# A change to a kernel

A Trainium2 kernel in raw Bass. Each change is traced through the code before it is run; then its result is given, and at the end why.

## The inputs

From the reference program:

~~~python
D_MODEL = 1024
BATCH = 1
SEQ = 2048
DEPTH = 2
CHUNK = 64
D_MIX = D_MODEL
N_GROUPS = 4
GROUP_W = D_MIX // N_GROUPS
HEAD_DIM = 64
N_HEADS_G = GROUP_W // HEAD_DIM
FOX_BLOCK = 128
SWA_WINDOW = 128
SWA_CHUNKS = SWA_WINDOW // CHUNK
SWA_KV_HEADS = 2
KV_W = SWA_KV_HEADS * HEAD_DIM
RWKV_LORA = 64
RWKV_PRE = 3 * GROUP_W + 2 * RWKV_LORA
CONV_WIDTH = 3
ROPE_THETA = 10000.0
EPS = 1e-6
RWKV_LN_EPS = 64e-5
IN_COLS = (GROUP_W, GROUP_W, GROUP_W, N_HEADS_G, GROUP_W,
           RWKV_PRE, GROUP_W,
           GROUP_W, KV_W, KV_W, GROUP_W,
           GROUP_W, GROUP_W, GROUP_W, GROUP_W)
D_IN = 3 * GROUP_W + N_HEADS_G + GROUP_W + RWKV_PRE + GROUP_W + GROUP_W + 2 * KV_W + GROUP_W + 4 * GROUP_W
kernel_name = "hybrid_fox_rwkv7_swa_shortconv_trunk"
_drawn_inputs = setup_inputs
def setup_inputs(seed: int = 0) -> dict:
    key = jax.random.key(seed)
    ks = jax.random.split(key, 24)
    f32 = jnp.float32
    L = DEPTH
    def nrm(k, shape, scale):
        return jax.random.normal(k, shape, f32) * scale
    return {
        "x": nrm(ks[0], (BATCH, SEQ, D_MODEL), 1.0),
        "norm_g": 1.0 + nrm(ks[1], (L, D_MODEL), 0.02),
        "w_in": nrm(ks[2], (L, D_MODEL, D_IN), D_MODEL ** -0.5),
        "fox_b_f": 2.0 + nrm(ks[3], (L, N_HEADS_G), 0.5),
        "fox_q_norm": 1.0 + nrm(ks[4], (L, HEAD_DIM), 0.02),
        "fox_k_norm": 1.0 + nrm(ks[5], (L, HEAD_DIM), 0.02),
        "rwkv_mu": jax.random.uniform(ks[6], (L, RWKV_PRE), f32),
        "rwkv_w0": -3.0 + nrm(ks[7], (L, GROUP_W), 0.5),
        "rwkv_w_up": nrm(ks[8], (L, RWKV_LORA, GROUP_W), 0.1 * RWKV_LORA ** -0.5),
        "rwkv_a0": nrm(ks[9], (L, GROUP_W), 0.1),
        "rwkv_a_up": nrm(ks[10], (L, RWKV_LORA, GROUP_W), 0.5 * RWKV_LORA ** -0.5),
        "rwkv_k_k": 0.85 + nrm(ks[11], (L, GROUP_W), 0.05),
        "rwkv_k_a": 1.0 + nrm(ks[12], (L, GROUP_W), 0.05),
        "rwkv_r_k": nrm(ks[13], (L, N_HEADS_G, HEAD_DIM), 0.1),
        "rwkv_ln_g": 1.0 + nrm(ks[14], (L, GROUP_W), 0.02),
        "rwkv_ln_b": nrm(ks[15], (L, GROUP_W), 0.02),
        "swa_sinks": nrm(ks[16], (L, N_HEADS_G), 0.5),
        "swa_q_norm": 1.0 + nrm(ks[17], (L, HEAD_DIM), 0.02),
        "swa_k_norm": 1.0 + nrm(ks[18], (L, HEAD_DIM), 0.02),
        "conv_w": nrm(ks[19], (L, CONV_WIDTH, GROUP_W), CONV_WIDTH ** -0.5),
        "w_out": nrm(ks[20], (L, D_MIX, D_MODEL), D_MIX ** -0.5),
    }
def setup_inputs(seed=0):
    import zlib
    import numpy as np
    out = dict(_drawn_inputs(seed))
    spreads = {}
    factors = {'fox_q_norm': 8.0,
     'fox_k_norm': 8.0,
     'rwkv_w_up': 8.0,
     'rwkv_a0': 3.029,
     'rwkv_k_k': 4.39,
     'rwkv_ln_g': 7.222,
     'rwkv_ln_b': 6.724,
     'swa_sinks': 8.0,
     'swa_q_norm': 8.0,
     'swa_k_norm': 8.0}
    for name, (base, spread) in spreads.items():
        noise = np.random.default_rng([zlib.crc32(name.encode()), seed]).standard_normal(out[name].shape)
        drawn = base * np.exp(spread * noise) if base else spread * noise
        out[name] = __import__('jax').numpy.asarray(drawn.astype(out[name].dtype))
    for name, factor in factors.items():
        out[name] = (out[name] * factor).astype(out[name].dtype)
    return out
~~~

## The kernel

This version passes the check below. Parts that the changes do not touch are left out, as marked.

~~~python
import concourse.bass as bass
from concourse import mybir
from contextlib import ExitStack
import numpy as np
F32 = mybir.dt.float32
F32R = mybir.dt.float32r
BF16 = mybir.dt.bfloat16
ALU = mybir.AluOpType
ACT = mybir.ActivationFunctionType
AX = mybir.AxisListType
L, T, DM = 2, 2048, 1024
GW, HD, NH = 256, 64, 4
DIN = 3972
KC = DM // 128
TB = 512
NB = T // TB
# ... lines 17 to 48 left out
class Projector:
    def __init__(self, P, nc, l, w_in, h_hi, h_lo, projT):
        self.sems = P.sems
        self.nc, self.wl, self.h_hi, self.h_lo, self.projT = nc, lay(w_in, l), h_hi, h_lo, projT
        self.raw = P.sb("raw", [128, KC, 128])
        self.w_hi = [P.sb(f"w_hi{q}", [128, KC, 128], F32R) for q in range(2)]
        self.w_lo = [P.sb(f"w_lo{q}", [128, KC, 128], F32R) for q in range(2)]
        self.stage = [P.sb(f"stage{q}", [128, TB]) for q in range(2)]
        self.acc = [P.ps(f"acc{q}", [128, TB]) for q in range(2)]
        self.raw_in, self.raw_free, self.whi_rdy = P.sem("raw_in"), P.sem("raw_free"), P.sem("whi_rdy")
        self.w_rdy, self.w_free, self.acc_rdy, self.acc_free, self.stage_rdy, self.stage_st = (
            [P.sem(f"{n}{q}") for q in range(2)] for n in ("w_rdy", "w_free", "acc_rdy", "acc_free", "stage_rdy", "stage_st"))
    def act_start(self, act, first=0):
        act.sem_inc(self.raw_free, 1)
        act.sem_inc(self.w_free[first], 1)
# ... lines 64 to 70 left out
    def act_split(self, act, q, m=128):
# ... lines 72 to 75 left out
        self.nc.scalar.activation(self.w_hi[q][:, :, 0:m], self.raw[:, :, 0:m], ACT.Copy).then_inc(self.whi_rdy, 1)
    def pool_weights(self, pool, q, m=128, G=None):
        pool.wait_ge(self.whi_rdy, 1)
        pool.sem_inc(self.whi_rdy, -1)
        (G or self.nc.gpsimd).tensor_tensor(self.w_lo[q][:, :, 0:m], self.raw[:, :, 0:m], self.w_hi[q][:, :, 0:m].bitcast(F32), ALU.subtract).then_inc(self.w_rdy[q], 1)
        pool.drain().then_inc(self.raw_free, 1)
    def pe_tile(self, pe, q, m=128, par=None, frees=0):
# ... lines 83 to 85 left out
        for b in range(NB):
# ... lines 87 to 89 left out
            cols, acc = slice(b * TB, (b + 1) * TB), self.acc[e][0:m, :]
            for k in range(KC):
# ... lines 92 to 97 left out
                ins = M(acc, self.w_lo[q][:, k, 0:m], self.h_hi[:, k, cols], start=False, stop=(k == KC - 1))
                if k == KC - 1:
# ... lines 100 to 109 left out
    def sp_store(self, sp, r, b, m=128, par=None):
# ... lines 111 to 113 left out
        sp.dma_start(self.projT[bass.ds(r, m), PAD + b * TB:PAD + (b + 1) * TB], self.stage[e][0:m, :]).then_inc(self.stage_st[e], 16)
def phase_project(nc, l, x, par, consts, projT, h_hi, h_lo, J):
    with ExitStack() as ctx:
        P = Phase(nc, ctx, f"pj{l}")
        two = range(2)
        pars, ident = P.sb("pars", [128, NPAR]), P.sb("ident", [128, 128])
        NX, NG, BT = 4, 3, TB // 128
        xb = [P.sb(f"xb{q}", [128, DM]) for q in range(NX)]
        hg = [P.sb(f"hg{q}", [128, KC, 128]) for q in range(NG)]
# ... lines 123 to 126 left out
        pt = [P.ps(f"pt{q}", [128, KC, 128]) for q in two]
# ... lines 128 to 226 left out
        def _(pe):
            pe.wait_ge(s["c_in"], 16)
            def turn(t):
# ... lines 230 to 232 left out
                for k in range(KC):
# ... lines 234 to 238 left out
            for b in range(NB):
# ... lines 240 to 242 left out
                for i in range(BT):
                    if b + 1 < NB:
                        turn(BT * (b + 1) + i)
                    for _ in range(KC if i < 3 else 3 * KC):
# ... lines 247 to 254 left out
        def _(v):
# ... lines 256 to 259 left out
            gain = pars[:, C_NG:C_NG + KC].rearrange("p (k o) -> p k o", o=1).to_broadcast([128, KC, 128])
# ... lines 261 to 290 left out
assert {sum(n for _, n in plan) for plan in (PREP_FILL, PREP_FIRST, SCAN_FILL, SCAN_FIRST)} == {3 * KC * NB}
def units_done(plan, stage):
    unit, before = 3 * KC, 0
# ... lines 294 to 297 left out
def phase_rwkv_prep(nc, l, projT, par, lora, consts, rw, pend, J):
    with ExitStack() as ctx:
        P = Phase(nc, ctx, f"rp{l}")
        two = range(2)
# ... lines 302 to 314 left out
        names = ("c_in", "half_rdy", "xs_rdy", "v_rdy", "v_st", "th_rdy", "lora_rdy", "t_rdy", "cum_rdy", "exp_rdy", "sqk_rdy", "ssk_rdy", "mx_rdy", "nrm_rdy", "rk_rdy", "bs_rdy", "out_rdy", "out_st", "pend_st")
# ... lines 316 to 325 left out
        def _(sp):
# ... lines 327 to 333 left out
            def body(i, q, row, follows):
                if 0 < i < NU - 1:
                    load(i + 1, 1 - q)
                sp.wait_ge(s["v_rdy"], 1)
                sp.sem_inc(s["v_rdy"], -1)
# ... lines 339 to 359 left out
        def _(v):
# ... lines 361 to 367 left out
            def body(i, q, row, follows):
# ... lines 369 to 379 left out
                ins.then_inc(s["v_rdy"], 1)
# ... lines 381 to 385 left out
                v.wait_ge(s["t_rdy"], 1)
                v.sem_inc(s["t_rdy"], -1)
# ... lines 388 to 422 left out
        def _(act):
# ... lines 424 to 429 left out
            def body(i, q, row, follows):
# ... lines 431 to 433 left out
                A(th, xs[0:64, 6, :], ACT.Tanh).then_inc(s["th_rdy"], 1)
# ... lines 435 to 441 left out
                ins.then_inc(s["t_rdy"], 1)
# ... lines 443 to 462 left out
        def _(pe):
            M = nc.tensor.matmul
            def body(i, q, row, follows):
# ... lines 466 to 472 left out
                pe.wait_ge(s["th_rdy"], 1)
                pe.sem_inc(s["th_rdy"], -1)
# ... lines 475 to 493 left out
def phase_rwkv_scan(nc, l, rw, pend, par, consts, masks, rope, fa, qk, mixT, projT, J):
    with ExitStack() as ctx:
        P = Phase(nc, ctx, f"rs{l}")
        two = range(2)
# ... lines 498 to 509 left out
        E = P.sb("E", [128, 2, NH, 64])
# ... lines 511 to 550 left out
        def each(v, *shape):
            return v.rearrange("p (o q c) -> p o q c", o=1, q=1).to_broadcast(list(shape))
# ... lines 553 to 567 left out
        def load_chunks(eng, t, e, first):
            for n, buf in ((0, cr[e][:, :, 0, :]), (1, cr[e][:, :, 1, :]), (2, bt[:]), (3, kt[:]))[first:first + 2]:
# ... lines 570 to 573 left out
        def _(sp):
# ... lines 575 to 588 left out
            def store_norm(u):
# ... lines 590 to 593 left out
                else:
                    for part, buf in ((0, qh[plain.index(u) % 2][:].bitcast(F32)), (1, qx[e][:])):
                        row = (r // 2 * 2 + part) * GW + r % 2 * 128
# ... lines 597 to 665 left out
            sp.dma_start(fa.rearrange("(h k) (n c) -> h k n c", k=4, c=128)[:, 2], consts[0:NH, 128:256].rearrange("h (n c) -> h n c", n=1).to_broadcast([NH, T // 128, 128])).then_inc(s["f_one"], 16)
# ... lines 667 to 677 left out
            for q in range(3):
                sp.wait_ge(q_st[q], max(n for u, n in enumerate(stores) if u % 3 == q))
# ... lines 680 to 682 left out
        def _(pool):
# ... lines 684 to 724 left out
            for buf, c, n in ((gain, 0, 2), (gain, 4, 2), (gainp, 0, 2)):
                G.tensor_scalar(buf[:, c:c + n], buf[:, c:c + n], HD ** -0.5, None, ALU.mult)
# ... lines 727 to 863 left out
        def _(v):
# ... lines 865 to 868 left out
            for e in two:
                V.tensor_copy(cr[e][:, :, 2, :], eye.rearrange("p (o t) -> p o t", o=1).to_broadcast([128, NH, 64]))
# ... lines 871 to 875 left out
            def body(t, row, e):
# ... lines 877 to 907 left out
                V.tensor_tensor_scan(fc, one[:].to_broadcast([NH, GB]), ff, carry[:], ALU.mult, ALU.add)
# ... lines 909 to 912 left out
                for c, k, m in ((0, 2, "s_m"), (1, 1, "s2_m")):
                    o = half[1 - c]
                    take(v, s[m])
                    ins = V.tensor_tensor(heads(S[o]), pair(k, 0)[o], heads(pe_all[o, :, bass.ds(t * 2 + c, 1)].to_broadcast([64, NH, 64])), ALU.mult)
# ... lines 917 to 922 left out
                V.scalar_tensor_tensor(yc[:], ym[:].to_broadcast([128, NH, 64]), -1.0 / HD, yt[:], ALU.mult, ALU.add)
# ... lines 924 to 928 left out
                V.tensor_scalar(yv[:], yv[:], 1.0 / HD, LN_EPS, ALU.mult, ALU.add)
                v.drain().then_inc(s["yv_d"], 1)
                take(v, s["yr_a"])
                V.tensor_tensor(yq[:], yc[:], yv[:].to_broadcast([128, NH, 64]), ALU.mult)
# ... lines 933 to 935 left out
        def _(act):
# ... lines 937 to 953 left out
            def factor(t, i):
                if (t, i) in unit:
# ... lines 956 to 958 left out
                    A(f, bk[:, 3, UB:2 * UB], ACT.Ln, bias=eps[:], scale=1.0 / HD)
# ... lines 960 to 1027 left out
class Early:
    GC, PIECES = 4, 5
    def __init__(self, P, l, projT, par, w_out):
        two = range(2)
        self.B = B = self.GC * CH
        self.projT, self.par, self.w, self.sems = projT, lay(par, l), lay(w_out, l), P.sems
        self.wo_hi, self.wo_lo = P.sb("wo_hi", [128, KC, DM], F32R), P.sb("wo_lo", [128, KC, DM], F32R)
        self.rows, self.vs0 = P.sb("rows", [128, 5, 2 * TB]), P.sb("vs0", [128, NT, 128])
        self.conv, self.yo = P.sb("conv", [128, 2, B]), P.sb("yo", [128, 2, TB])
# ... lines 1037 to 1045 left out
        self.g = piece(KC * B).rearrange("p (k t) -> p k t", k=KC)
        self.pars = piece(NPAR)
        at = 2 * B + 2 * (PAD + B)
        self.q1 = flat[:, at:at + 2 * B].rearrange("p (q t) -> p q t", q=2)
        self.k1, self.v1 = (flat[:, at + 2 * B + i * (PAD + B):at + 2 * B + (i + 1) * (PAD + B)] for i in two)
        self.raw = [self.vs0[:].rearrange("p j c -> p (j c)")[:, DM * i:DM * (i + 1)] for i in two]
        self.th = self.vs0[:].rearrange("p j c -> p (j c)").rearrange("p (k t) -> p k t", k=KC)
        self.y0 = self.raw[0].rearrange("p (k t) -> p k t", k=4)
        self.bv0 = self.raw[1][:, 0:2 * B].rearrange("p (k t) -> p k t", k=2)
        self.a_in, self.g_in, self.cv_in = ([P.sem(f"{n}{e}") for e in two] for n in ("a_in", "g_in", "cv_in"))
        self.p_in, self.w_in = P.sem("p_in"), [P.sem(f"w_in{c}") for c in range(KC)]
        self.conv_done, self.y0_in, self.bv0_in, self.yo_st = P.sem("conv_done"), P.sem("y0_in"), P.sem("bv0_in"), [P.sem(f"yo_st{b}") for b in two]
    def block(self, n):
        return T // self.B - 1 - n
    def load_attention(self, sp, n, q, k, v):
        B, e, half, projT = self.B, n % 2, [slice(0, 64), slice(64, 128)], self.projT
        n = self.block(n)
        sp.dma_start(k, projT[R_SK:R_SK + 128, n * B:n * B + PAD + B]).then_inc(self.a_in[e], 16)
        for h in range(2):
            sp.dma_start(q[half[h]], projT[R_SQ + 128 * h:R_SQ + 128 * h + 128, PAD + n * B:PAD + (n + 1) * B].rearrange("(q c) t -> c q t", c=64)).then_inc(self.a_in[e], 16)
        sp.dma_start(v, projT[R_SV:R_SV + 128, n * B:n * B + PAD + B]).then_inc(self.a_in[e], 16)
    def load_gates(self, sp, n, cv, g):
        B, e, half, projT = self.B, n % 2, [slice(0, 64), slice(64, 128)], self.projT
        n = self.block(n)
        for i, r in enumerate((R_CB, R_CC, R_CX)):
            sp.dma_start(cv[:, i], projT[r:r + GW, n * B + PAD - 2:(n + 1) * B + PAD].rearrange("(k p) t -> p k t", p=128)).then_inc(self.cv_in[e], 16)
        for i, r in ((0, R_FG), (2, R_RG), (6, R_CG)):
            sp.dma_start(g[:, i:i + 2, :], projT[r:r + GW, PAD + n * B:PAD + (n + 1) * B].rearrange("(k p) t -> p k t", p=128)).then_inc(self.g_in[e], 16)
        for h in range(2):
            sp.dma_start(g[half[h], 4:6, :], projT[R_SG + 128 * h:R_SG + 128 * h + 128, PAD + n * B:PAD + (n + 1) * B].rearrange("(q c) t -> c q t", c=64)).then_inc(self.g_in[e], 16)
    def load_weights(self, sp, c):
        if c in (4, 5):
            for h in range(2):
                r = 2 * GW + 128 * h + 64 * (c - 4)
                sp.dma_start(self.raw[c % 2][64 * h:64 * h + 64, :], self.w[r:r + 64, :]).then_inc(self.w_in[c], 16)
        else:
            sp.dma_start(self.raw[c % 2], self.w[c * 128:(c + 1) * 128, :]).then_inc(self.w_in[c], 16)
    def convolution(self, v, V):
        cv, y, pars, B, two = self.cv, self.conv, self.pars, self.B, range(2)
        v.wait_ge(self.cv_in[0], 48)
        v.wait_ge(self.p_in, 16)
        for p in two:
            V.tensor_tensor(cv[:, 1, p], cv[:, 1, p], cv[:, 2, p], ALU.mult)
            yield
        v.drain()
        for p in two:
            V.tensor_scalar(y[:, p, :], cv[:, 1, p, 2:B + 2], pars[:, C_CW + 4 + p:C_CW + 5 + p], None, ALU.mult)
        yield
        for w in (1, 0):
            v.drain()
            for p in two:
                V.scalar_tensor_tensor(y[:, p, :], cv[:, 1, p, w:B + w], pars[:, C_CW + 2 * w + p:C_CW + 2 * w + p + 1], y[:, p, :], ALU.mult, ALU.add)
                yield
        v.drain()
        V.tensor_tensor(y[:], y[:], cv[:, 0, :, 2:B + 2], ALU.mult).then_inc(self.conv_done, 1)
        yield
    def load_values(self, sp, mixT, rw, c):
        tok = slice(self.block(0) * self.B, (self.block(0) + 1) * self.B)
        if c == 0:
            sp.dma_start(self.y0, mixT[0:512, tok].rearrange("(k p) t -> p k t", p=128)).then_inc(self.y0_in, 16)
        else:
            sp.dma_start(self.bv0, rw[5 * GW:6 * GW, tok].rearrange("(k p) t -> p k t", p=128)).then_inc(self.bv0_in, 16)
def phase_fox(nc, l, projT, fa, qk, consts, mixT, rw, E):
    with ExitStack() as ctx:
        P = Phase(nc, ctx, f"fx{l}")
        two = range(2)
        NQ, QT = T // TB, TB // 128
        NR = 2 * NQ
        KX = HD + 3
        ident, cm = E.ident, P.sb("cm", [128, 128])
        identb, cmb = E.identb, P.sb("cmb", [128, 128], BF16)
        ones = P.sb("ones", [128, HD])
        rows = E.rows[:].rearrange("p k (e t) -> p k e t", e=2)
        rv = rows[:, 4]
        high, low = (w[:].rearrange("p k c -> p (k c)") for w in (E.wo_hi, E.wo_lo))
        Q1, K1 = ([[high[:, (i + h) * T:(i + h + 1) * T] for h in two], [P.sb(f"{n}1{h}", [128, T], F32R) for h in two]] for n, i in (("qa", 0), ("ka", 2)))
        Q2, K2 = ([[low[:, (i + h) * T:(i + h + 1) * T] for h in two], [P.sb(f"{n}1{h}", [128, T], F32R) for h in two]] for n, i in (("qb", 0), ("kb", 2)))
        vs = [E.vs0, P.sb("vs1", [128, NT, 128])]
        NP = 4
        prob = [P.sb(f"prob{q}", [128, 2, TB]) for q in range(NP)]
        sumd, sump = ([P.sb(f"{n}{e}", [128, 2, TB]) for e in two] for n in ("sumd", "sump"))
        nm = [P.sb(f"nm{p}", [128, 2, NT, NQ]) for p in two]
# ... lines 1128 to 1139 stand in the diff
        block = ctx.enter_context(nc.Block())
        rounds = [(0, Q) for Q in range(NQ)] + [(1, NQ - 1 - Q) for Q in range(NQ)]
        blocks = [min(R + 1, NQ) if R < NQ else 2 * NQ for R in range(NR)]
        stat = [[(t, c) for t in range(QT * Q, QT * Q + QT) for c in range(Q + 1)] for Q in range(NQ)]
        keys = [QT * Q + QT for Q in range(NQ)]
        def width(t, c):
            return min(TB, (t + 1) * 128 - c * TB)
        def plan():
            beside = []
            splits = {R: [("v", B, 0) for B in bs] for R, bs in ((0, (0, 1)), (1, (2,)), (2, (3, 4)), (3, (5, 6, 7)))}
            for R in range(NR):
                n, todo = len(stat[rounds[R][1]]), splits.get(R, [])
                for i in range(n):
                    if todo and i >= n - (2 if R else 1) * len(todo):
                        beside.append(todo.pop(0))
                    beside.append(("s", R, i))
                beside.append(("x", R, 0))
            turns, order, done, ns, nm = [], [], 0, 0, 0
            total = sum(len(stat[Q]) for p, Q in rounds)
            start = [sum(keys[Q] for p, Q in rounds[:R]) for R in range(NR)]
            due = [sum(len(stat[Q]) for p, Q in rounds[:R + 1]) for R in range(NR)]
            def ahead(goal):
                nonlocal done, ns
                while done < len(beside) and (ns < goal or beside[done][0] == "x"):
                    if beside[done][0] == "x" and turns:
                        order.append(turns.pop(0)[1])
                    order.append(beside[done])
                    ns += beside[done][0] == "s"
                    if beside[done][0] == "x":
                        r = beside[done][1]
                        turns.append((min(nm + 4, max(nm, start[r] - 1)), ("l", r, 0)))
                    done += 1
            def turned(now):
                while turns and turns[0][0] <= now:
                    order.append(turns.pop(0)[1])
            ahead(len(stat[0]))
            turned(1)
            ahead(len(stat[0]) + 3)
            for R in range(NR):
                for j in range(keys[rounds[R][1]]):
                    turned(nm)
                    order.append(("m", R, j))
                    nm += 1
                    if R > 0 and j == 0:
                        order.append(("o", R - 1, 0))
                    if R > 0 and j == 2:
                        order.append(("u", R - 1, 0))
                    goal = 0
                    for r in range(1, NR):
                        if nm + 4 >= start[r - 1]:
                            goal = due[r - 1] + (due[r] - due[r - 1]) * min(1, (nm + 4 - start[r - 1]) / (start[r] - start[r - 1]))
                    goal = int(goal)
                    ahead(min(total, goal))
            return order + [("o", NR - 1, 0), ("u", NR - 1, 0)]
        order = plan()
        lt_n = {}
        for k, R, x in order:
            if k in "lvu":
                lt_n[k, R] = len(lt_n) + 1
        tiles = [(R, j) for R in range(NR) for j in range(keys[rounds[R][1]])]
        last = [sum(keys[Q] for p, Q in rounds[:R + 1]) for R in range(NR)]
        def by_pool(n):
# ... lines 1202 to 1208 stand in the diff
        def _(sp):
            def store(R):
                p, Q = rounds[R]
                sp.wait_ge(s["yo_rdy"], R + 1)
                sp.dma_start(mixT[2 * p * HD:2 * p * HD + 128, Q * TB:(Q + 1) * TB], yo[:, R % 2]).then_inc(yo_st[R % 2], 16)
            def places(R):
                p, b = R // NQ, R % NQ
                return p, slice(b * TB, (b + 1) * TB), [slice((2 * p + h) * HD, (2 * p + h + 1) * HD) for h in two]
            qh, ql, kh, kl = (qk[n * GW:(n + 1) * GW] for n in range(4))
            def load_high(R):
                p, cols, rows_of = places(R)
                for h in two:
                    sp.dma_start(Q2[p][h][0:HD, cols].bitcast(F32), qh[rows_of[h], cols]).then_inc(a_in[R], 16)
# ... lines 1222 to 1228 stand in the diff
                p, cols, rows_of = places(R)
                for h in two:
                    for buf, lo, hi in ((Q1[p][h], ql, qh), (K1[p][h], kh, kl)):
                        sp.dma_start(buf[0:HD, cols].bitcast(F32), lo[rows_of[h], cols]).then_inc(b_in[R], 16)
                        sp.dma_start(buf[HD:128, cols].bitcast(F32), hi[rows_of[h], cols]).then_inc(b_in[R], 16)
            def load_values(R):
                p, b = R // NQ, R % NQ
                if R > 1:
                    sp.wait_ge(s["lt_rdy"], lt_n["v", R - 2])
# ... lines 1238 to 1245 stand in the diff
            def weights(c):
                if c > 1:
                    sp.wait_ge(s["wlo_rdy"], c - 1)
                E.load_weights(sp, c)
            for R in range(1, NR):
                if R == NQ:
                    sp.wait_ge(s["lt_rdy"], max(lt_n["v", NR - 2], lt_n["v", NR - 1]))
                    E.load_gates(sp, 0, E.cv, E.g)
                    sp.dma_start(E.pars, E.par).then_inc(E.p_in, 16)
                    E.load_attention(sp, 0, E.q, E.k, E.v)
                    sp.wait_ge(s["gate_d"], 2)
                    for c in range(3):
                        weights(c)
                store(R)
                if R == NQ:
                    for c in range(3, KC):
                        weights(c)
                if R == NQ + 1:
                    sp.wait_ge(yo_st[0], 16 * 3)
                    sp.wait_ge(yo_st[1], 16 * 2)
                    sp.wait_ge(E.conv_done, 1)
                    E.load_attention(sp, 1, E.q1, E.k1, E.v1)
                    for c in two:
                        sp.wait_ge(s["wlo_rdy"], KC - 1 + c)
                        E.load_values(sp, mixT, rw, c)
        @block.gpsimd
        def _(pool):
            G = nc.gpsimd
            G.memset(ones[:], 1.0)
            G.memset(LS[:], 1.0)
            pool.drain()
            G.memset(fill[HD:128], 0.0)
            pool.drain()
            G.memset(fill[HD:HD + 2, 0:1], 1.0)
            pool.drain()
            def filled(part, c, p, a, n):
# ... lines 1282 to 1289 stand in the diff
            filled(Q2, 0, 1, 0, T)
            nt = 0
            for k, R, x in order:
                p, Q = divmod(R, NQ) if k == "v" else rounds[R]
                if k == "m":
                    if by_pool(nt):
                        lo = max(0, x - QT * Q) * 128
                        pool.wait_ge(s["p_rdy"], 2 * (nt + 1))
                        pool.drain()
                        if x == 1:
                            if R > 2:
                                pool.wait_ge(s["lt_rdy"], lt_n["u", R - 2])
                            G.tensor_copy(sump[R % 2][:], prob[nt % NP][:]).then_inc(s["add_p"], 1)
                        else:
                            G.tensor_tensor(sump[R % 2][:, :, lo:TB], sump[R % 2][:, :, lo:TB], prob[nt % NP][:, :, lo:TB], ALU.add).then_inc(s["add_p"], 1)
                    if nt in LOWER:
                        c = LOWER[nt]
                        pool.wait_ge(s["whi_rdy"], c + 1)
                        G.tensor_tensor(E.wo_lo[:, c, :], E.raw[c % 2], E.wo_hi[:, c, :].bitcast(F32), ALU.subtract).then_inc(s["wlo_rdy"], 1)
                    nt += 1
        @block.tensor
        def _(pe):
            M, Tr = nc.tensor.matmul, nc.tensor.transpose
            pe.wait_ge(s["c_in"], 32)
            pe.wait_ge(s["c_rdy"], 1)
            ns = nt = 0
            late = None
            def values(R, j, i):
                p, Q = rounds[R]
                lo = max(0, j - QT * Q) * 128
                pe.wait_ge(s["p_rdy"], 2 * (i + 1))
                if j == 0 and R > 0:
                    pe.wait_ge(s["o_free"], R)
                for h in two:
                    ins = M(O[64 * h:64 * h + 64, lo:TB], vs[p][:, j, 64 * h:64 * h + 64], prob[i % NP][:, h, lo:TB], start=(j == 0), stop=(j == keys[Q] - 1))
                ins.then_inc(s["pv_done"], 1)
            for k, R, x in order:
                p, Q = divmod(R, NQ) if k == "v" else rounds[R]
                if k == "v":
                    pe.wait_ge(v_in[R % 2], 16 * (R // 2 + 1))
                    if lt_n[k, R] > 1:
                        pe.wait_ge(s["lt_free"], lt_n[k, R] - 1)
                    for j in range(QT):
                        ins = Tr(LT[:, j * 128:(j + 1) * 128], rv[:, R % 2, j * 128:(j + 1) * 128], ident[:])
                    ins.then_inc(s["lt_rdy"], 1)
                if k == "s":
# ... lines 1336 to 1342 stand in the diff
                        pe.wait_ge(s["m_rdy"], ns - 1)
                    for h in two:
                        ins = M(SS[ns % 2][:, h, 0:w], Q2[p][h][:, t * 128:(t + 1) * 128], K2[p][h][:, c * TB:c * TB + w], start=True, stop=(c < Q))
                        if c == Q:
                            ins = M(SS[ns % 2][:, h, w - 128:w], identb[:], cmb[:], start=False, stop=True)
                    ins.then_inc(s["s_rdy"], 1)
                    ns += 1
                if k == "l":
                    pe.wait_ge(s["x_rdy"], R + 1)
                    pe.wait_ge(s["lt_free"], lt_n[k, R] - 1)
                    for j in range(QT):
                        ins = Tr(LT[0:KX, j * 128:(j + 1) * 128], LS[:, j, :], ident[:])
                    ins.then_inc(s["lt_rdy"], 1)
                if k == "m":
                    lo = max(0, x - QT * Q) * 128
                    diag = x >= QT * Q
                    if x == 0:
                        for b in range(blocks[R]):
                            pe.wait_ge(b_in[b], 128)
                        pe.wait_ge(s["l_rdy"], R + 1)
                        pe.wait_ge(s["v_rdy"], blocks[R])
                    for h in two:
                        if nt > 0:
                            pe.wait_ge(s["p_rdy"], 2 * nt - 1 + h)
                        o, a, b = ST[h][:, lo:TB], slice(x * 128, (x + 1) * 128), slice(Q * TB + lo, (Q + 1) * TB)
                        M(o, K1[p][h][:, a], Q1[p][h][:, b], start=True, stop=False)
                        ins = M(o, K2[p][h][:, a], Q2[p][h][:, b], start=False, stop=not diag)
                        if diag:
                            ins = M(ST[h][:, lo:lo + 128], cmb[:], identb[:], start=False, stop=True)
                        ins.then_inc(s["t_rdy"], 1)
                    if late is not None:
                        values(*late)
                    late = (R, x, nt)
                    nt += 1
                if k == "o" and R == NR - 1:
                    values(*late)
                if k == "u":
                    n = last[R] - 1
                    pe.wait_ge(s["add_d"], adds_d[n])
                    if Q > 0:
                        pe.wait_ge(s["add_p"], adds_p[n])
                    pe.wait_ge(s["lt_free"], lt_n[k, R] - 1)
                    for h in two:
                        ins = M(LT[64 * h:64 * h + 64, :], ones[:], sumd[R % 2][:, h, :], start=True, stop=(Q == 0))
                    if Q > 0:
                        for h in two:
                            ins = M(LT[64 * h:64 * h + 64, :], ones[:], sump[R % 2][:, h, :], start=False, stop=True)
                    ins.then_inc(s["lt_rdy"], 1)
# ... lines 1391 to 1396 stand in the diff
            v.drain().then_inc(s["c_rdy"], 1)
            ns = nt = 0
            late = None
            steps = E.convolution(v, V)
            def add(R, j, i):
                if by_pool(i):
                    return
                Q = rounds[R][1]
                lo = max(0, j - QT * Q) * 128
                v.wait_ge(s["p_rdy"], 2 * (i + 1))
                if j == 0:
                    if R > 1:
                        v.wait_ge(s["lt_rdy"], lt_n["u", R - 2])
                    V.tensor_copy(sumd[R % 2][:], prob[i % NP][:]).then_inc(s["add_d"], 1)
                else:
                    v.drain()
                    V.tensor_tensor(sumd[R % 2][:, :, lo:TB], sumd[R % 2][:, :, lo:TB], prob[i % NP][:, :, lo:TB], ALU.add).then_inc(s["add_d"], 1)
            for k, R, x in order:
                p, Q = divmod(R, NQ) if k == "v" else rounds[R]
                if k == "v":
                    v.wait_ge(s["lt_rdy"], lt_n[k, R])
                    V.tensor_copy(vs[p][:, QT * Q:QT * Q + QT, :], LT[:].rearrange("p (j c) -> p j c", j=QT)).then_inc(s["lt_free"], 1)
                    v.drain().then_inc(s["v_rdy"], 1)
                if k == "s":
                    t, c = stat[Q][x]
                    v.wait_ge(s["s_rdy"], ns + 1)
                    V.tensor_reduce(nm[p][:, :, t, c:c + 1], SS[ns % 2][:, :, 0:width(t, c)], AX.X, ALU.max, negate=True).then_inc(s["m_rdy"], 1)
                    ns += 1
                if k == "x":
                    if R > 0:
                        v.wait_ge(s["lt_rdy"], lt_n["l", R - 1])
                    v.drain()
                    for h in two:
                        a = (HD + 2, HD // 2 + 2)[h]
                        ins = V.tensor_reduce(LS[:, :, a:a + 1].rearrange("p t o -> p (t o)"), nm[p][:, h, QT * Q:QT * Q + QT, 0:Q + 1], AX.X, ALU.min)
                    ins.then_inc(s["x_rdy"], 1)
                if k == "m":
                    if late is not None:
                        add(*late)
                    if nt in CONV:
                        next(steps, None)
                    if nt in GATE:
                        i = 4 * GATE[nt]
                        v.wait_ge(s["th_rdy"], 1)
                        V.scalar_tensor_tensor(E.g[:, i:i + 4, :], E.th[:, i:i + 4, :], 1.0, E.g[:, i:i + 4, :], ALU.add, ALU.mult).then_inc(s["gate_d"], 1)
                    late = (R, x, nt)
                    nt += 1
                if k == "o":
                    if R == NR - 1:
                        add(*late)
                if k == "u":
                    if R == NR - 1:
                        v.wait_ge(E.y0_in, 16)
                        v.wait_ge(s["b_rdy"], 1)
                        for p in two:
                            V.scalar_tensor_tensor(E.y0[:, 2 + p, :], E.y0[:, 2 + p, :], E.pars[:, C_LG + p:C_LG + p + 1], E.bv0[:, p, :], ALU.mult, ALU.add)
                        v.drain()
                        for c, out_ in ((0, E.y0[:, 0:2]), (2, E.y0[:, 2:4]), (6, E.conv[:])):
                            V.scalar_tensor_tensor(out_, E.g[:, c:c + 2, :], 0.5, out_, ALU.mult, ALU.mult)
                    v.wait_ge(s["rl_rdy"], R + 1)
                    v.wait_ge(s["o_free"], R + 1)
                    V.tensor_tensor(yo[:, R % 2], yo[:, R % 2], rl[:], ALU.mult).then_inc(s["rl_free"], 1)
                    v.drain().then_inc(s["yo_rdy"], 1)
        @block.scalar
        def _(act):
            A = nc.scalar.activation
            act.dma_start(ident[:], consts[:, 0:128]).then_inc(s["c_in"], 16)
            act.dma_start(cm[:], consts[:, 1024:1152]).then_inc(s["c_in"], 16)
            nc.scalar.preload_act_table_set("natural_log_exp_and_others")
            nt = 0
            late = None
            def inverse(R):
                act.wait_ge(s["lt_rdy"], lt_n["u", R])
                if R > 0:
                    act.wait_ge(s["rl_free"], R)
                A(rl[:], LT[:], ACT.Ln).then_inc(s["lt_free"], 1)
                act.drain()
                A(rl[:], rl[:], ACT.Exp, scale=-1.0).then_inc(s["rl_rdy"], 1)
            for k, R, x in order:
                p, Q = divmod(R, NQ) if k == "v" else rounds[R]
                c = slice(Q * TB, (Q + 1) * TB)
                if k == "l":
                    act.wait_ge(s["lt_rdy"], lt_n[k, R])
                    for h in two:
                        a = (HD, HD // 2)[h]
                        ins = A(Q2[p][h][HD:KX, c], LT[a:a + 3, :], ACT.Copy)
                    ins.then_inc(s["lt_free"], 1)
                    act.drain().then_inc(s["l_rdy"], 1)
                if k == "o":
                    act.wait_ge(s["pv_done"], last[R])
                    if R > 1:
                        act.wait_ge(yo_st[R % 2], 16 * (R // 2))
                    A(yo[:, R % 2], O[:], ACT.Copy).then_inc(s["o_free"], 1)
                    if R == NR - 1:
                        act.wait_ge(E.bv0_in, 16)
                        for p in two:
                            ins = A(E.bv0[:, p, :], E.bv0[:, p, :], ACT.Identity, bias=E.pars[:, C_LB + p:C_LB + p + 1])
                        ins.then_inc(s["b_rdy"], 1)
                if k == "m":
                    lo = max(0, x - QT * Q) * 128
                    if nt >= NP:
                        act.wait_ge(s["pv_done"], nt - NP + 1)
                        act.wait_ge(s["add_d"], adds_d[nt - NP])
                        if adds_p[nt - NP]:
                            act.wait_ge(s["add_p"], adds_p[nt - NP])
                    for h in two:
                        act.wait_ge(s["t_rdy"], 2 * nt + 1 + h)
                        A(prob[nt % NP][:, h, lo:TB], ST[h][:, lo:TB], ACT.Exp).then_inc(s["p_rdy"], 1)
                    if nt in TANH:
                        act.wait_ge(E.g_in[0], 80)
                        act.wait_ge(s["pv_done"], second)
                        A(E.th, E.g, ACT.Tanh, scale=0.5).then_inc(s["th_rdy"], 1)
                    if nt in SPLIT:
                        i = SPLIT[nt]
                        act.wait_ge(E.w_in[i], 32 if i in (4, 5) else 16)
                        act.wait_ge(s["t_rdy"], 2 * second)
                        A(E.wo_hi[:, i, :], E.raw[i % 2], ACT.Copy).then_inc(s["whi_rdy"], 1)
# ... lines 1514 to 1516 left out
def phase_swa_out(nc, l, projT, rw, mixT, source, target, E):
    with ExitStack() as ctx:
        P = Phase(nc, ctx, f"so{l}")
        two = range(2)
# ... lines 1521 to 1532 left out
        y, g = [P.sb(f"y{e}", [128, KC, B]) for e in two], [E.g, P.sb("g1", [128, KC, B])[:]]
# ... lines 1534 to 1536 left out
        m_hi, m_lo = ([P.sb(f"{n}{e}", [128, KC, B], F32R) for e in two] for n in ("m_hi", "m_lo"))
        NS = 4
        stage = [P.sb(f"stage{d}", [128, TB]) for d in range(NS)]
        S, PT = P.ps("S", [128, 2, GC, 128]), P.ps("PT", [128, 2, GC, 128])
        O, VT = P.ps("O", [128, GC, 2, CH]), P.ps("VT", [128, GC, 128])
        acc = [P.ps(f"acc{e}", [128, TB]) for e in two]
        names = ("c_rdy", "s_rdy", "s_free", "x_rdy", "e_rdy", "l_rdy", "p_rdy", "t_rdy", "t_ev", "v_tr", "v_ev", "o_rdy", "o_ev",
                 "th_rdy", "g_rdy", "bv_rdy", "mix_rdy", "hi_rdy", "lo_rdy", "acc_rdy", "acc_free", "out_rdy")
# ... lines 1545 to 1550 left out
        def _(sp):
# ... lines 1552 to 1556 left out
            def load_values(n):
                e, tok = n % 2, slice(E.block(n) * B, (E.block(n) + 1) * B)
                if n == 2:
                    for b in two:
                        sp.wait_ge(E.yo_st[b], 16 * (T // TB))
                sp.dma_start(y[e][:, 0:4, :], mixT[0:512, tok].rearrange("(k p) t -> p k t", p=128)).then_inc(y_in[e], 16)
                sp.dma_start(bv[e][:], rw[5 * GW:6 * GW, tok].rearrange("(k p) t -> p k t", p=128)).then_inc(y_in[e], 16)
            def load_rest(n):
# ... lines 1565 to 1567 left out
                load_values(n)
            def part(x, n, d):
                r = E.block(n) * B + d // 2 * 128
                return x[r:r + 128, d % 2 * TB:(d % 2 + 1) * TB]
            def load_x(n, d):
                if n > 0:
                    sp.wait_ge(x_st[d], 16 * n)
                sp.dma_start(stage[d][:], part(source, n, d)).then_inc(x_in[d], 16)
            def store(n, d):
                sp.wait_ge(s["out_rdy"], NS * n + d + 1)
                sp.dma_start(part(target, n, d), stage[d][:]).then_inc(x_st[d], 16)
# ... lines 1579 to 1596 left out
        def _(act):
# ... lines 1598 to 1618 left out
            def turned(n):
                act.wait_ge(s["t_rdy"], n + 1)
# ... lines 1621 to 1636 left out
            for n in range(N):
                m = n + 1
                if m < N:
# ... lines 1640 to 1644 left out
                    A(th, g[m % 2], ACT.Tanh, scale=0.5).then_inc(s["th_rdy"], 1)
# ... lines 1646 to 1654 left out
        def _(pool):
            G = nc.gpsimd
            def normalise(n):
                e = n % 2
                pool.wait_ge(s["l_rdy"], n + 1)
                G.tensor_tensor(pr[e][:], pr[e][:], ls[e][:].rearrange("p g (n o) -> p g n o", o=1).to_broadcast([128, 2, GC, 128]), ALU.mult).then_inc(s["p_rdy"], 1)
# ... lines 1661 to 1676 left out
        def _(pe):
            M, Tr = nc.tensor.matmul, nc.tensor.transpose
            pe.wait_ge(s["c_rdy"], 1)
            def scores(n):
# ... lines 1681 to 1684 left out
                for i in range(GC):
                    first = 64 if E.block(n) == 0 and i == 0 else 0
                    if first:
                        for h in two:
                            M(S[:, h, 0, 0:CH], identb[:], none[:], start=True, stop=True)
                    for u in two:
                        for h in two:
                            ins = M(S[half[u], h, i, first:128], q[e][half[h], u, i * CH:(i + 1) * CH], k[e][half[h], i * CH + first:i * CH + 128], start=True, stop=True)
                ins.then_inc(s["s_rdy"], 1)
            def turns(n):
                pe.wait_ge(s["p_rdy"], n + 1)
# ... lines 1696 to 1700 left out
                ins.then_inc(s["t_rdy"], 1)
# ... lines 1702 to 1715 left out
            def product(n, d, first=0, end=KC):
                e, t = n % 2, NS * n + d
                rows, cols = slice(d // 2 * 128, (d // 2 + 1) * 128), slice(d % 2 * TB, (d % 2 + 1) * TB)
# ... lines 1719 to 1721 left out
                for i, c in list(enumerate(KO))[first:end]:
# ... lines 1723 to 1726 left out
                    ins = M(a, m_hi[e][:, c, rows], wo_lo[:, c, cols], start=False, stop=(i == KC - 1))
                if end == KC:
# ... lines 1729 to 1755 left out
        def _(ve):
# ... lines 1757 to 1761 left out
            sinks = sink[:].to_broadcast([128, 2, GC])
            def maxima(n):
# ... lines 1764 to 1769 left out
                if n > 1:
                    ve.wait_ge(s["t_rdy"], n - 1)
                V.tensor_tensor(es[e][:], sinks, mx[e][:], ALU.subtract)
                V.tensor_tensor(pr[e][:], S[:], mx[e][:].rearrange("p g (n o) -> p g n o", o=1).to_broadcast([128, 2, GC, 128]), ALU.subtract).then_inc(s["s_free"], 1)
                ve.drain().then_inc(s["x_rdy"], 1)
            def sums(n):
                e = n % 2
                ve.wait_ge(s["e_rdy"], n + 1)
                if n > 1:
                    ve.wait_ge(s["p_rdy"], n - 1)
# ... lines 1780 to 1784 left out
                ve.drain().then_inc(s["l_rdy"], 1)
# ... lines 1786 to 1800 left out
            def gates(n):
                g_ = g[n % 2]
                ve.wait_ge(s["th_rdy"], n)
# ... lines 1804 to 1844 left out
def hybrid_trunk(nc, x, w_in, w_out, par, lora, consts, masks, rope, out, layers=L, debug=None):
# ... lines 1846 to 1851 left out
    for l in range(layers):
        source, target = (x if l == 0 else x1), (out if l == layers - 1 else x1)
        with nc.sbuf_tensor(f"h_hi{l}", [128, KC, T], F32R) as h_hi, nc.sbuf_tensor(f"h_lo{l}", [128, KC, T], F32R) as h_lo:
# ... lines 1855 to 1859 left out
        with ExitStack() as ctx:
            E = Early(Phase(nc, ctx, f"ea{l}", closes=False), l, projT, par, w_out)
            phase_fox(nc, l, projT, fa, qk, consts, mixT, rw, E)
            phase_swa_out(nc, l, projT, rw, mixT, source, target, E)
def constants():
# ... lines 1865 to 1867 left out
    reset = np.tile(np.where(np.arange(TB) % CH == 0, 0.0, 1.0), (128, 1))
# ... lines 1869 to 1886 left out
    half = HD // 2
# ... lines 1888 to 1921 left out
~~~

## The check

Each version is built for the chip and then run in the instruction-level simulator with its race detector on. The run must end, and the outputs must be finite and agree with the reference within bounds. A version can fail by a data race, a semaphore race, a deadlock, NaN or inf, wrong values, a read of memory that it has not written, or a refusal by the build. The simulator fills memory that was never written with NaN and refuses most reads of bytes that still belong to an earlier tile. The race detector takes semaphore waits and drains, with what follows from them, as order. Queue order serves between TensorE's matmuls and transposes, except in the row-tile case below; on another engine it does not order a compute instruction's write after an earlier compute instruction's read, whatever the distance. It also counts as data races, when nothing orders them, two engines on one PSUM bank and 32-partition quadrant, reads included; two matmuls from different row tiles of one tiling mode into one bank and quadrant; and two Pool instructions in which different Q7 cores both read or both write the same 16 partitions, the cores being counted from each operand's start partition. A wait on an engine's compute instruction covers its earlier compute instructions. Most reads of SBUF or PSUM bytes last written under another tensor's name are refused, padding included.

## Change 1, to the kernel above

~~~diff
--- before.py
+++ after.py
@@ -1128,12 +1128,13 @@
         LS = P.sb("LS", [128, QT, KX])
         fill = P.sb("fill", [128, 2])
         rl = P.sb("rl", [128, TB])
+        first = rl[:, 0:2]
         yo = E.yo
         SS = [P.ps(f"SS{q}", [128, 2, TB]) for q in two]
         ST = [P.ps(f"ST{h}", [128, TB]) for h in two]
         O, LT = P.ps("O", [128, TB]), P.ps("LT", [128, TB])
         names = ("c_in", "c_rdy", "s_rdy", "m_rdy", "x_rdy",
-                 "lt_rdy", "lt_free", "l_rdy", "v_rdy", "t_rdy", "p_rdy", "pv_done", "add_d", "add_p", "rl_rdy", "o_free", "rl_free", "yo_rdy", "one_rdy", "zero_rdy", "whi_rdy", "wlo_rdy", "th_rdy", "gate_d", "b_rdy")
+                 "lt_rdy", "lt_free", "l_rdy", "v_rdy", "t_rdy", "p_rdy", "pv_done", "add_d", "add_p", "rl_rdy", "o_free", "rl_free", "yo_rdy", "one_rdy", "zero_rdy", "whi_rdy", "wlo_rdy", "th_rdy", "gate_d", "b_rdy", "zero0_rdy", "one0_rdy")
         s = {n: P.sem(n) for n in names}
         v_in, yo_st = [P.sem(f"v_in{b}") for b in two], E.yo_st
         a_in, b_in = ([P.sem(f"{n}{R}") for R in range(2 * NQ)] for n in ("a_in", "b_in"))
@@ -1202,7 +1203,9 @@
             R, j = tiles[n]
             return rounds[R][1] > 0 and j % 2 == 1
         second = last[NQ - 1]
-        SPLIT, LOWER, TANH, CONV, GATE = ({second + int(a + d * i): i for i in range(n)} for a, d, n in ((15, 2.25, KC), (16, 2.25, KC), (10, 1, 1), (14, 1, 8), (11, 1, 2)))
+        TANH, CONV, GATE = ({second + a + i: i for i in range(n)} for a, n in ((10, 1), (14, 8), (11, 2)))
+        SPLIT = {second + n: c for c, n in enumerate((15, 17, 19, 21, 24, 26, 30, 32))}
+        LOWER = SPLIT
         adds_p = [sum(by_pool(i) for i in range(n + 1)) for n in range(len(tiles))]
         adds_d = [n + 1 - adds_p[n] for n in range(len(tiles))]
         @block.sync
@@ -1222,7 +1225,10 @@
                     sp.dma_start(K2[p][h][0:HD, cols].bitcast(F32), kh[rows_of[h], cols]).then_inc(a_in[R], 16)
             def load_decay(R):
                 p, cols, rows_of = places(R)
-                sp.wait_ge(s["zero_rdy"], 1 if R == 0 else 2 if R < NQ else 3)
+                if R == 0:
+                    sp.wait_ge(s["zero0_rdy"], 1)
+                else:
+                    sp.wait_ge(s["zero_rdy"], 1 if R < NQ else 2)
                 for h in two:
                     sp.dma_start(K2[p][h][HD:KX, cols].bitcast(F32), fa[4 * (2 * p + h):4 * (2 * p + h) + 3, cols]).then_inc(a_in[R], 16)
             def load_full(R):
@@ -1238,8 +1244,14 @@
                 sp.dma_start(rv[:, R % 2], projT[R_FV + 2 * p * HD:R_FV + 2 * p * HD + 128, PAD + b * TB:PAD + (b + 1) * TB]).then_inc(v_in[R % 2], 16)
             for R in range(NR):
                 load_high(R)
-                load_values(R)
-                load_decay(R)
+                if R == 0:
+                    load_values(0)
+                    load_decay(0)
+                    load_values(1)
+                else:
+                    if R > 1:
+                        load_values(R)
+                    load_decay(R)
                 load_full(R)
                 if R == 5:
                     store(0)
@@ -1282,8 +1294,6 @@
                 for h in two:
                     G.tensor_copy(part[p][h][HD:128, a:a + n], fill[HD:128, c:c + 1].to_broadcast([128 - HD, n]))
                 pool.drain().then_inc(s["one_rdy" if c == 0 else "zero_rdy"], 1)
-            filled(K2, 1, 0, 0, TB)
-            filled(Q2, 0, 0, 0, TB)
             filled(K2, 1, 0, TB, T - TB)
             filled(Q2, 0, 0, TB, T - TB)
             filled(K2, 1, 1, 0, T)
@@ -1336,7 +1346,10 @@
                     t, c = stat[Q][x]
                     w = width(t, c)
                     if x == 0:
-                        pe.wait_ge(s["one_rdy"], min(3, R + 1))
+                        if R == 0:
+                            pe.wait_ge(s["one0_rdy"], 1)
+                        else:
+                            pe.wait_ge(s["one_rdy"], min(2, R))
                         for b in range(blocks[R]):
                             pe.wait_ge(a_in[b], 96)
                     if ns > 1:
@@ -1391,6 +1404,14 @@
         @block.vector
         def _(v):
             V = nc.vector
+            V.memset(first[HD:128], 0.0)
+            v.drain()
+            V.memset(first[HD:HD + 2, 0:1], 1.0)
+            v.drain()
+            for part, c, name in ((K2, 1, "zero0_rdy"), (Q2, 0, "one0_rdy")):
+                for h in two:
+                    V.tensor_copy(part[0][h][HD:128, 0:TB], first[HD:128, c:c + 1].to_broadcast([128 - HD, TB]))
+                v.drain().then_inc(s[name], 1)
             v.wait_ge(s["c_in"], 32)
             V.tensor_copy(identb[:], ident[:])
             V.tensor_copy(cmb[:], cm[:])
~~~

### Trace

1. The hunks, in order.
- Hunk 1: a view `first = rl[:, 0:2]` of the fp32 tile `rl`; new semaphores `zero0_rdy`, `one0_rdy`.
- Hunk 2: `SPLIT` gets offsets (15, 17, 19, 21, 24, 26, 30, 32); `LOWER = SPLIT`; `TANH`, `CONV`, `GATE` are rewritten. Touches `E.raw`, `wo_hi`, `wo_lo`, `whi_rdy`, `wlo_rdy`, `w_in`.
- Hunk 3: `load_decay` waits on `zero0_rdy` for R = 0, else on `zero_rdy` at 1 or 2.
- Hunk 4: `load_values(1)` moves ahead of `load_full(0)`.
- Hunk 5: two Pool `filled` calls for columns 0:TB of `K2[0]`, `Q2[0]` are removed.
- Hunk 6: the PE wait becomes `one0_rdy` for R = 0, else `one_rdy >= min(2, R)`.
- Hunk 7: VectorE memsets `first` and fills rows 64:128, columns 0:512, of `K2[0][h]` and `Q2[0][h]`.

2. Pool counts after the removal. The calls left are K2(p0, 512:2048), Q2(p0, 512:2048), K2(p1), Q2(p1). Each ends in `pool.drain().then_inc(...)`, so `zero_rdy` goes 1, 2 and `one_rdy` goes 1, 2. The removed calls carried no waits, only one increment each. For R = 1..3 `load_decay` writes rows 64:67 of `K2[0]` in columns R·512 onward and waits `zero_rdy >= 1`, the fill of 512:2048. For R = 4..7 it writes `K2[1]` and waits for 2. Both thresholds name the right fill and both are reachable.

3. PE thresholds. Round 0 has Q = 0, `stat` = tiles 0..3 with c = 0, so the "s" matmuls read `Q2[0]` and `K2[0]` columns below 512: `one0_rdy >= 1`. VectorE raises it by `v.drain()` after the Q2 copies, which follow the K2 copies, so both fills are complete. Round 1 (Q = 1) waits `one_rdy >= 1`; that drain follows Pool's K2 and Q2 fills of 512:2048. Rounds 2..7 wait for 2, which covers p = 1. Later rounds that read columns 0:512 sit behind the round 0 wait on the PE queue. `a_in[b]` still receives 4 + 2 DMAs = 96.

4. Do the new VectorE writes collide with DMAs or ACT? `load_high(0)` writes rows 0:64, the fills rows 64:128: disjoint. `load_decay(0)` overwrites rows 64:67 of `K2[0]` columns 0:512, after `zero0_rdy`, raised by the drain behind the K2 copies. ACT's "l" copy into `Q2[0][h][HD:KX, 0:512]` waits `lt_rdy`, raised by a PE transpose that waits `x_rdy`, a later VectorE instruction than the fill. Pool's fills touch other columns, or the p = 1 tiles.

5. The view `first`. `V.memset(first[HD:128], 0.0)` writes rows 64:128 of both columns under the name `rl`; a drain follows; then rows 64:66 of column 0 become 1.0; a drain; then the copies read rows 64:128. Every byte read is written, and each read-after-write has a drain. The values equal those of `fill`: column 1 all zero, column 0 ones at rows 64, 65. Is the first write of `rl` by ACT, `A(rl[:], LT[:], ACT.Ln)` in `inverse(0)`, ordered after these reads? It waits `lt_rdy >= lt_n["u", 0]`; that PE matmul waits `add_d`, which VectorE raises after the drained copies. The chain closes it.

6. Operand legality. Start partition 64 with 64 rows, and 64 with 2 rows, both at a quadrant start. Each copy has one SBUF input, fp32, zero-step broadcast along the free dim, with output an F32R view of `wo_lo`. No PSUM, no pair of SBUF inputs in different quadrants. The Trainium skill does not say that VectorE is barred from an F32R output or requires anything of it; this is the one point that the printed lines leave open. The writer name matches what PE reads, since `K2[0][h]` is the same view.

7. The moved `load_values(1)`. It writes `rv[:, 1]` and raises `v_in[1]` to 16; R = 1 has no wait inside `load_values`. SP order is now high(0), values(0), decay(0), values(1), full(0), high(1), decay(1), full(1), high(2), values(2). `values(2)` waits `lt_rdy >= lt_n["v", 0]`, `values(3)` waits for ("v", 1), which PE issues only after `v_in[1] >= 16`. So two DMAs on one `v_in` are never in flight together. No new wait precedes it except `zero0_rdy`, which VectorE raises with no wait of its own.

8. Tile numbers. `keys` = 4, 8, 12, 16, so `second` = 40. Rounds 4..7 have Q = 3, 2, 1, 0 and cover nt = 40..55, 56..67, 68..75, 76..79. `TANH` = {50}, `CONV` = 54..61, `GATE` = {51, 52}, as `int(a + 1·i)` gave before. Old `SPLIT`: 55, 57, 59, 61, 64, 66, 68, 70. New: 55, 57, 59, 61, 64, 66, 70, 72. `LOWER` was 56, 58, 60, 62, 65, 67, 69, 71 and is now the new `SPLIT`. All are below 80, so `whi_rdy` and `wlo_rdy` still reach 8.

9. Does `LOWER = SPLIT` form a cycle? At nt = n ACT issues both Exp (`p_rdy` = 2(n+1)), then the split after `w_in[i]`. Pool at n waits `p_rdy >= 2(n+1)` if `by_pool`, then `whi_rdy >= c+1`. ACT waits on Pool only through `adds_p[nt - NP]`, four tiles back. `weights(c)` needs `wlo_rdy >= c-1`, that is lower c-2, which needs split c-2, earlier on ACT. For c = 2 at nt 59: lower 0 at nt 55 needs `p_rdy >= 112` and `whi_rdy >= 1`, both raised by ACT at 55. No cycle there.

10. The SP chain at R = 4. `gate_d >= 2` comes from VectorE at nt 51, 52; then weights 0, 1, 2; then `store(4)` waits `yo_rdy >= 5`; then weights 3..7. ("o", 4) follows nt 56, ("u", 4) follows nt 58. Split 3 at nt 61 needs `store(4)` issued, which needs ACT's `inverse(4)`. Its call site is in lines 1514 to 1516, left out; nt 61 for split 3 is unchanged by the diff. Pool's ("u", 4) dependency `add_p >= adds_p[55]` is raised at nt 55 before lower 0's wait. Weights 6 and 7 need lowers 4 and 5 (nt 64, 66), before splits at 70, 72.

11. The later splits 6 and 7. SP stalls at R = 5 after `store(5)` on `wlo_rdy >= 7` and `>= 8`, now nt 70 and 72. Does ACT need anything behind that stall before nt 72? ("o", 5) after nt 68 waits `yo_st[1] >= 32`, stores 1 and 3. ("o", 6) after nt 76 waits `yo_st[0] >= 48`, stores 0, 2, 4. `bv0_in` and `y0_in` are awaited only at R = 7, after nt 79. `store(5)` needs `yo_rdy >= 6` from ("u", 5) after nt 70; split 6 at 70 needs only `w_in[6]`, issued before `store(5)`. Nothing waits backwards.

12. Buffer reuse. `raw[c % 2]` is reloaded after `wlo_rdy >= c-1`; that Pool read follows `whi_rdy`, so ACT's read is covered too. `y0` (`raw[0]`) waits for 7, lower 6; `bv0` (`raw[1]`) for 8, lower 7. Pool's write of `wo_lo[:, c]` overwrites `Q2[0]`/`K2[0]`: it follows `whi_rdy`, whose ACT instruction waited `t_rdy >= 80`, past the last matmul that reads them and so past VectorE's fill as well.

13. Weighing. No unordered pair, ambiguous wait or cycle was found. The riskiest new accesses are the reads of `first` against ACT's write of `rl`, closed by `act.wait_ge(s["lt_rdy"], lt_n["u", R])` through `add_d`, and the decay DMA over VectorE's fill, closed by `sp.wait_ge(s["zero0_rdy"], 1)`. The open point is the F32R output on VectorE at build time. The version is expected to pass.

Verdict before the run: it passes the check (chance of passing: 85 in 100).

### Result

The version failed with a data race.

~~~text
RaceCondition: Single-core race (core 0)
WRITE(fx0_LS) without proper synchronization with prior op WRITE(fx0_LS) which is Pool instruction #409, but this WRITE is only synchronized with Pool instructions through #407.
Prior Instruction I-15107 :  PL Memset out=[dt.float32@fx0_LS_set:[[268, 128], [1, 268]]] mode=Const constant=1065353216 
Current Instruction I-16632 : DVE TensorReduce out=[dt.float32@fx0_LS_set+66:[[268, 128], [67, 4]]] in=[dt.float32@fx0_nm0_set:[[128, 128], [4, 4], [1, 1]]] op=AluOpType.min axis=AxisListType.X 
~~~

## Trying a fix

The message names two writes of `LS`: Pool instruction #409, a memset to 1.0 (`G.memset(LS[:], 1.0)`), and the VectorE `tensor_reduce` under `k == "x"`, ordered with Pool only through #407. At R = 0 the old order was Pool's memset, its drains, `one_rdy`, PE's wait before the round 0 scores, `s_rdy`, VectorE. Change 1 made that wait `one0_rdy`, and the wait in `load_decay(0)`, whose DMAs PE also awaits through `a_in[0]`, `zero0_rdy`; VectorE raises both itself, so no Pool signal remains before the first "x". PE's transpose of `LS` behind `x_rdy` lost the order too. A repair must order the memset before both. Moving it to VectorE, ahead of the drains already there, does so without making round 0 wait for Pool again. Pool's `ones` needs no move: "u" of round 0 follows PE's `one_rdy >= 1`, taken in round 1.

~~~diff
--- before.py
+++ after.py
@@ -1285,5 +1285,4 @@
             G = nc.gpsimd
             G.memset(ones[:], 1.0)
-            G.memset(LS[:], 1.0)
             pool.drain()
             G.memset(fill[HD:128], 0.0)
@@ -1405,4 +1404,5 @@
         def _(v):
             V = nc.vector
+            V.memset(LS[:], 1.0)
             V.memset(first[HD:128], 0.0)
             v.drain()
~~~

VectorE now makes both writes of `LS`, with drains between them, and PE's transpose waits `x_rdy`, raised by the later one. No semaphore count or tile size changes. `fill` stays on Pool alone, and `ones` is covered by `one_rdy`. What remains is a second fault that the early stop hid, above all in the new `SPLIT` and `LOWER` schedule or the left-out lines; the counts recounted there close, so a pass is likely. Chance of passing: 88 in 100.

The patched version passed the check.

The run confirms the cause: with the `LS` memset on VectorE the whole version passes; it was not run on a chip. The fault is cured, with no new wait. VectorE's fills, and so `zero0_rdy` and `one0_rdy`, now stand behind one more memset. `ones` needs no such move. The new `SPLIT` and `LOWER` tile numbers ran to the end only together with the other hunks, so no run proves them alone.

## Why change 1 failed

The Trainium skill page "Trainium Architecture — The Big Picture" gives the rule: engines run in parallel and synchronize only through semaphores. In the passing kernel `pool.drain().then_inc(...)`, behind the memset, gave PE's round 0 wait that order, and `s_rdy` carried it to VectorE.

A chip has the same hazard: a late memset would replace the reduced values with 1.0. It is Pool's second instruction in the block, so this needs a slow Pool.

The trace in hindsight. No step named `LS`. Step 2 said "The removed calls carried no waits, only one increment each", and step 3 accepted "`one0_rdy >= 1`" after checking only the `K2` and `Q2` fills. Both took the old waits to protect nothing but those fills. Listing the Pool writes ahead of the first drained increment, with their next users, leads to the printed "x" branch, whose only wait is under `if R > 0`.

Step 13's "No unordered pair" is therefore false. The tile numbers of step 8 recount correctly. The open point of step 6, the F32R output on VectorE, was not the fault: those copies stand unchanged in the patched version, which passed.

To carry over. When a change drops a wait or moves a semaphore's producer to another engine, list every earlier read and write of the old engine that the old wait also covered, set-up memsets included. Then find a remaining wait chain from each to the next access by another engine that conflicts with it, above all on a first trip whose wait is skipped by `if R > 0`.
